# A change to a kernel

A Trainium2 kernel in Tile. Each change is traced through the code before it is run; then its result is given, and at the end why.

## The inputs

From the reference program:

~~~python
D_MODEL = 1024
BATCH = 1
SEQ = 512
DEPTH = 1
N_GROUPS_A = 8
GROUP_DIM_A = 64
WIDTH_A = N_GROUPS_A * GROUP_DIM_A
CHUNK = 128
N_HEADS_B = 8
HEAD_DIM_B = 64
WIDTH_B = N_HEADS_B * HEAD_DIM_B
MOBA_BLOCK = 256
MOBA_TOPK = 3
Q_BLOCK = 64
ROPE_THETA = 10000.0
D_FF = 2816
CONV_WIDTH = 3
DEEPNORM_ALPHA = (2.0 * DEPTH) ** 0.25
DEEPNORM_BETA = (8.0 * DEPTH) ** -0.25
LN_EPS = 1e-5
PROJ_WIDTH = 2 * WIDTH_A + 3 * WIDTH_B + 2 * D_MODEL
kernel_name = "hybrid_sgu_moba_convffn_deepnorm"
_first_inputs = setup_inputs
_narrow_inputs = setup_inputs
~~~

The reference program's inputs, by name, type and shape:

~~~text
x: float32 [1, 512, 1024]
w_in: float32 [1, 1024, 4608]
b_gate: float32 [1, 2048]
sgu_ln_g: float32 [1, 512]
sgu_ln_b: float32 [1, 512]
w_spatial: float32 [1, 8, 128, 128]
b_spatial: float32 [1, 8, 128]
w_branch_a: float32 [1, 512, 1024]
w_branch_b: float32 [1, 512, 1024]
w_out: float32 [1, 1024, 1024]
ln1_g: float32 [1, 1024]
ln1_b: float32 [1, 1024]
w_up: float32 [1, 1024, 5632]
conv_w: float32 [1, 3, 5632]
conv_b: float32 [1, 5632]
w_down: float32 [1, 2816, 1024]
ln2_g: float32 [1, 1024]
ln2_b: float32 [1, 1024]
~~~

## The kernel

This version passes the check below. Lines that stand in the diff are not repeated here, as marked.

~~~python
# ... lines 1 to 4 stand in the diff
from concourse import mybir
from concourse._compat import with_exitstack
from concourse.masks import make_identity
F32 = mybir.dt.float32
F32R = mybir.dt.float32r
AF = mybir.ActivationFunctionType
ALU = mybir.AluOpType
AX = mybir.AxisListType
P = 128
S = 512
TT = S // P
D = 1024
KT = D // P
W = 512
NG = 8
NH = 8
HD = 64
HP = NH // 2
FF = 2816
NP = FF // P
ALPHA = float(2.0 ** 0.25)
EPS = 1e-5
THETA = 10000.0
# ... lines 28 to 33 stand in the diff
C_OUT = C_BRANCH + 8
C_UP = C_OUT + 8
C_DOWN = C_UP + 2 * NP
N_CHUNKS = C_DOWN + 22
@with_exitstack
def decoder_layer(ctx: ExitStack, tc: tile.TileContext, wts, xT, x, rope, wsp, par, sgu_gb, ln_gb, out):
    nc = tc.nc
    ctx.enter_context(tc.manual_schedule())
    const = ctx.enter_context(tc.tile_pool(name="const", bufs=1))
    big = ctx.enter_context(tc.tile_pool(name="big", bufs=17))
    ring = ctx.enter_context(tc.tile_pool(name="ring", bufs=SPLIT_BUFS))
    raws = ctx.enter_context(tc.tile_pool(name="raws", bufs=RAW_BUFS))
# ... lines 46 to 72 stand in the diff
            i = state["split"]
            issue(i + 1)
            if i in resident:
                t = unit([P, 2, CH], F32R, f"res{i}")
                h, l = t[:, 0], t[:, 1]
            else:
                h = ring.tile([P, CH], F32R, tag="wh", name=f"wh{i}")
                l = ring.tile([P, CH], F32R, tag="wl", name=f"wl{i}")
            split(h, l, raw.pop(i))
            whl[i] = (h, l)
            state["split"] += 1
            issue(i + 1 + RAW_BUFS)
    def chunk(i, ahead=3):
        split_to(i + ahead)
        return whl.pop(i)
    def mm3(ps, wh, wl, ah, al, w_moving, start, stop):
        if w_moving:
            nc.tensor.matmul(ps, ah, wh, start=start, stop=False)
            nc.tensor.matmul(ps, ah, wl, start=False, stop=False)
            nc.tensor.matmul(ps, al, wh, start=False, stop=stop)
        else:
            nc.tensor.matmul(ps, wh, ah, start=start, stop=False)
            nc.tensor.matmul(ps, wh, al, start=False, stop=False)
            nc.tensor.matmul(ps, wl, ah, start=False, stop=stop)
    def hl_tiles(name, n):
        ts = [unit([P, 2, 2, 512], F32R, f"{name}{i}") for i in range(n)]
# ... lines 99 to 155 stand in the diff
        r = t2.tile([P, NH, HD], F32, tag="t2", name=f"{name}r{t}")
        m = t2.tile([P, NH, HD], F32, tag="t2", name=f"{name}m{t}")
        nc.vector.tensor_mul(m[:, :, 0:32], pv[:, :, 32:64], sinT[:, None, 0:32].to_broadcast([P, NH, 32]))
        nc.vector.tensor_mul(m[:, :, 32:64], pv[:, :, 0:32], sinT[:, None, 32:64].to_broadcast([P, NH, 32]))
# ... lines 160 to 284 stand in the diff
    mt, mh, ml = hl_tiles("m", KT // 2)
    for f in range(KT):
        h, l = chunk(C_BRANCH + f)
# ... lines 288 to 294 stand in the diff
            c = slice((4 + k) * P, (5 + k) * P)
            mm3(pb, h[:, c], l[:, c], ybh(k), ybl(k), False, k == 0, k == 3)
        nc.vector.tensor_mul(ga, pa, ga)
        nc.vector.tensor_mul(gb, pb, gb)
        nc.vector.tensor_add(ga, ga, gb)
        split(mh(f), ml(f), ga)
        if f == 2:
# ... lines 302 to 427 stand in the diff
def _tok_chunks(w):
    r = _rows(w, 512)
    nb, _, kt, _ = r.shape
    return r.reshape(nb, P, kt // 2, 2, 512).transpose(0, 2, 1, 3, 4).reshape(-1, P, CH)
def _feat_chunks(w):
    return _rows(w, P).reshape(-1, P, w.shape[0])
def _rope_tables():
    half = HD // 2
    inv = np.float32(THETA) ** (-np.arange(half, dtype=np.float32) / np.float32(half))
    ang = np.arange(S, dtype=np.float32)[:, None] * inv[None, :].astype(np.float32)
    cos, sin = np.cos(ang), np.sin(ang)
    cc = np.concatenate([cos, cos], 1)
    ss = np.concatenate([-sin, sin], 1)
    sc = np.float32(HD ** -0.5)
    t = np.stack([cc * sc, ss * sc, cc, ss]).astype(np.float32)
    return np.ascontiguousarray(t.reshape(4, TT, P, HD).transpose(2, 0, 1, 3))
def kernel(**inputs):
    import concourse.bacc as bacc
    from concourse.bass_utils import run_bass_kernel_spmd
    a = {k: np.asarray(v) for k, v in inputs.items()}
    w_in = a["w_in"][0]
    cuts = np.cumsum([0, W, W, W, W, W, D, D])
    uA, vA, qB, kB, vB, gA, gB = (w_in[:, cuts[i]:cuts[i + 1]] for i in range(7))
    up = a["w_up"][0]
    up = _feat_chunks(up).reshape(2, NP, P, CH).transpose(1, 0, 2, 3).reshape(-1, P, CH)
    br = np.concatenate([_feat_chunks(a["w_branch_a"][0]), _feat_chunks(a["w_branch_b"][0])], axis=2)
    wts = np.concatenate([_tok_chunks(kB), _tok_chunks(qB), _tok_chunks(vA), _tok_chunks(uA), _tok_chunks(vB),
                          _feat_chunks(gA), _feat_chunks(gB), br, _tok_chunks(a["w_out"][0]), up,
                          _tok_chunks(a["w_down"][0])])
    x = a["x"][0]
    col = lambda v: v.reshape(-1, P).T
    par = np.concatenate([col(a["b_gate"][0]), a["b_spatial"][0].T,
                          *(col(a["conv_w"][0, k]) for k in range(3)), col(a["conv_b"][0]),
                          np.zeros((P, 8), np.float32)], axis=1)
    feeds = {
        "wts": wts,
        "xT": x.T.reshape(KT, P, S).transpose(1, 0, 2),
        "x": x.reshape(TT, P, D).transpose(1, 0, 2),
        "rope": _rope_tables(),
        "wsp": a["w_spatial"][0].transpose(2, 0, 1),
        "par": par,
        "sgu_gb": np.concatenate([a["sgu_ln_g"][0], a["sgu_ln_b"][0]]),
        "ln_gb": np.stack([np.concatenate([a["ln1_g"][0], a["ln1_b"][0]]),
                           np.concatenate([a["ln2_g"][0], a["ln2_b"][0]])]),
    }
    feeds = {k: np.ascontiguousarray(v) for k, v in feeds.items()}
    nc = bacc.Bacc("TRN2", target_bir_lowering=False, num_devices=1)
    aps = [nc.dram_tensor(k, v.shape, mybir.dt.from_np(v.dtype), kind="ExternalInput").ap() for k, v in feeds.items()]
    o = nc.dram_tensor("y", (S, D), F32, kind="ExternalOutput").ap()
    with tile.TileContext(nc) as tc:
        decoder_layer(tc, *aps, o)
    r = run_bass_kernel_spmd(nc, [feeds], core_ids=[0])
    return r.results[0]["y"].reshape(1, S, D)
~~~

## The check

Each version is built for the chip and then run in the instruction-level simulator with its race detector on. The run must end, and the outputs must be finite and agree with the reference within bounds. A version can fail by a data race, a semaphore race, a deadlock, NaN or inf, wrong values, a read of memory that it has not written, or a refusal by the build. The simulator fills memory that was never written with NaN and refuses most reads of bytes that still belong to an earlier tile. Tile gives a tile its slot at its first write; tiles of one tag take their slots in the order in which the code first writes them, while other ready work may be reordered; a deadlock over slots is found when the kernel is built.

## Change 1, to the kernel above

~~~diff
--- before.py
+++ after.py
@@ -1,4 +1,6 @@
+from collections import deque
 from contextlib import ExitStack
+from functools import partial
 import numpy as np
 import concourse.bass as bass
 import concourse.tile as tile
@@ -28,6 +30,7 @@
 CH = 1024
 RAW_BUFS = 3
 SPLIT_BUFS = 3
+WAKE = 16
 N_TOK = 5
 C_GATE = 4 * N_TOK
 C_BRANCH = C_GATE + 16
@@ -46,27 +49,52 @@
     t4 = ctx.enter_context(tc.tile_pool(name="t4", bufs=4))
     t2 = ctx.enter_context(tc.tile_pool(name="t2", bufs=3))
     small = ctx.enter_context(tc.tile_pool(name="small", bufs=4))
-    pacc = ctx.enter_context(tc.tile_pool(name="pacc", bufs=4, space=bass.MemoryType.PSUM))
-    pw2 = ctx.enter_context(tc.tile_pool(name="pw2", bufs=2, space=bass.MemoryType.PSUM))
+    psum = ctx.enter_context(tc.tile_pool(name="psum", bufs=1, space=bass.MemoryType.PSUM))
     def unit(shape, dt, name):
         return big.tile(shape, dt, tag="u", name=name)
-    def acc(name):
-        return pacc.tile([P, 512], F32, tag="acc", name=name)
-    def w2(name):
-        return pw2.tile([P, 2, 512], F32, tag="w2", name=name)
+    def bank(i, name):
+        return psum.tile([P, 512], F32, tag=f"bank{i}", name=name)
     def f32(ap):
         return ap.bitcast(F32)
     def split(hi, lo, src):
         nc.scalar.activation(hi, src, AF.Copy)
         nc.vector.tensor_sub(lo, src, f32(hi))
+    fill = deque()
+    def tick(n=1):
+        for _ in range(min(n, len(fill))):
+            fill.popleft()()
+    def flush():
+        tick(len(fill))
+    prm = const.tile([P, 208], F32, name="prm")
+    bg = prm[:, 0:16]
+    bs = prm[:, 16:24]
+    cw = prm[:, 24:24 + 132].rearrange("p (k f) -> p k f", k=3)
+    cb = prm[:, 156:200]
+    lnp = const.tile([P, 2, D], F32, name="lnp")
+    tabs = unit([P, 2, 4, 4, 64], F32, "tabs")
+    sgb = tabs[:, 1].rearrange("p a b c -> p (a b c)")
+    wt = unit([P, 2, NG, P], F32, "wt")
     raw, whl = {}, {}
     state = {"dma": 0, "split": 0}
-    resident = set(range(C_OUT + 4, C_OUT + 8)) | set(range(N_CHUNKS - 4, N_CHUNKS))
+    resident = set(range(C_OUT + 4, C_OUT + 8)) | {C_UP + 3} | set(range(N_CHUNKS - 4, N_CHUNKS))
+    with_chunk = {
+        5: lambda: nc.sync.dma_start(tabs[:, 0], rope),
+        8: lambda: nc.sync.dma_start(sgb, sgu_gb.partition_broadcast(P)),
+        9: lambda: nc.sync.dma_start(wt[:, 0], wsp),
+        10: lambda: nc.sync.dma_start(prm, par),
+    }
     def issue(n):
         while state["dma"] < min(n, N_CHUNKS):
             i = state["dma"]
             raw[i] = raws.tile([P, CH], F32, tag="raw", name=f"raw{i}")
-            nc.sync.dma_start(raw[i], wts[i])
+            if i == 0:
+                for kk in range(2):
+                    c = slice(kk * 512, (kk + 1) * 512)
+                    nc.sync.dma_start(raw[i][:, c], wts[i][:, c])
+            else:
+                nc.sync.dma_start(raw[i], wts[i])
+            if i in with_chunk:
+                with_chunk[i]()
             state["dma"] += 1
     def split_to(n):
         while state["split"] < min(n, N_CHUNKS):
@@ -99,57 +127,68 @@
         hi = lambda k: ts[k // 2][:, k % 2, 0]
         lo = lambda k: ts[k // 2][:, k % 2, 1]
         return ts, hi, lo
-    xs, xh, xl = hl_tiles("xT", KT // 2)
-    xraw = []
-    for i in range(KT // 2):
-        r = t4.tile([P, 2, 512], F32, tag="t4", name=f"xr{i}")
-        nc.scalar.dma_start(r, xT[:, 2 * i:2 * i + 2])
-        xraw.append(r)
-    issue(RAW_BUFS)
     ident = const.tile([P, P], F32, name="ident")
     make_identity(nc, ident)
+    wake = bank(7, "wake")
+    for i in range(WAKE):
+        nc.tensor.matmul(wake[:, 0:P], ident, ident, start=True, stop=True)
+    xs, xh, xl = hl_tiles("xT", KT // 2)
+    xraw = [t4.tile([P, 2, 512], F32, tag="t4", name=f"xr{i}") for i in range(KT // 2)]
+    nc.scalar.dma_start(xraw[0][:, 0], xT[:, 0])
+    issue(1)
+    nc.scalar.dma_start(xraw[0][:, 1], xT[:, 1])
+    for i in range(1, KT // 2):
+        nc.sync.dma_start(xraw[i], xT[:, 2 * i:2 * i + 2])
+        issue(min(i + 1, RAW_BUFS))
+    issue(RAW_BUFS)
     mask = const.tile([P, P], F32, name="mask")
     nc.gpsimd.memset(mask, 0.0)
     nc.gpsimd.affine_select(mask, mask, pattern=[[-1, P]], compare_op=ALU.is_ge, fill=-3.0e38,
                             base=0, channel_multiplier=1)
     mhalf = const.tile([P, TT], F32, name="mhalf")
     nc.gpsimd.memset(mhalf, -0.5)
-    tabs = unit([P, 2, 4, 4, 64], F32, "tabs")
-    nc.gpsimd.dma_start(tabs[:, 0], rope)
-    nc.gpsimd.dma_start(tabs[:, 1].rearrange("p a b c -> p (a b c)"), sgu_gb.partition_broadcast(P))
-    sgb = tabs[:, 1].rearrange("p a b c -> p (a b c)")
-    wt = unit([P, 2, NG, P], F32, "wt")
-    nc.gpsimd.dma_start(wt[:, 0], wsp)
-    prm = const.tile([P, 208], F32, name="prm")
-    nc.gpsimd.dma_start(prm, par)
-    bg = prm[:, 0:16]
-    bs = prm[:, 16:24]
-    cw = prm[:, 24:24 + 132].rearrange("p (k f) -> p k f", k=3)
-    cb = prm[:, 156:200]
-    lnp = const.tile([P, 2, D], F32, name="lnp")
-    nc.gpsimd.affine_select(wt[:, 1], wt[:, 0], pattern=[[0, NG], [1, P]], compare_op=ALU.is_ge, fill=0.0,
-                            base=0, channel_multiplier=-1)
-    def proj_block(b, banks):
+    def first_splits():
+        h = ring.tile([P, CH], F32R, tag="wh", name="wh0")
+        l = ring.tile([P, CH], F32R, tag="wl", name="wl0")
+        r = raw.pop(0)
+        for kk in range(2):
+            c = slice(kk * 512, (kk + 1) * 512)
+            nc.scalar.activation(xh(kk), xraw[0][:, kk], AF.Copy)
+            nc.vector.tensor_copy(h[:, c], r[:, c])
+            nc.vector.tensor_sub(l[:, c], r[:, c], f32(h[:, c]))
+            nc.vector.tensor_sub(xl(kk), xraw[0][:, kk], f32(xh(kk)))
+        whl[0] = (h, l)
+        state["split"] = 1
+        issue(1 + RAW_BUFS)
+    def proj_block(b, banks, hooks, done=None):
         for j in range(4):
             if b == 0:
                 if j == 0:
-                    split(xs[0][:, :, 0], xs[0][:, :, 1], xraw[0])
-                    split_to(1)
-                    split(xs[1][:, :, 0], xs[1][:, :, 1], xraw[1])
-                elif j + 1 < 4:
+                    first_splits()
+                if j + 1 < 4:
                     split(xs[j + 1][:, :, 0], xs[j + 1][:, :, 1], xraw[j + 1])
-            h, l = chunk(4 * b + j)
-            for kk in range(2):
+            h, l = chunk(4 * b + j, 2 if b == 0 and j < 2 else 3)
+            if j in hooks:
+                hooks[j]()
+            tok = lambda t: slice(t * P, (t + 1) * P)
+            wc = lambda kk: slice(kk * 512, (kk + 1) * 512)
+            if b == 0 and j == 0:
+                for a, w in ((xh, h), (xh, l), (xl, h)):
+                    for t in range(TT):
+                        nc.tensor.matmul(banks[t], a(0)[:, tok(t)], w[:, wc(0)], start=(a is xh and w is h), stop=False)
+            for i in range(2 * TT):
+                kk, t = (i // TT, i % TT) if j < 3 else (i % 2, i // 2)
                 k = 2 * j + kk
-                for t in range(TT):
-                    tok = slice(t * P, (t + 1) * P)
-                    mm3(banks[t], h[:, kk * 512:(kk + 1) * 512], l[:, kk * 512:(kk + 1) * 512],
-                        xh(k)[:, tok], xl(k)[:, tok], True, k == 0, k == KT - 1)
-    def acc_banks(name):
-        return [acc(f"{name}{t}") for t in range(TT)]
-    def w2_banks(name):
-        a, b = w2(name + "a"), w2(name + "b")
-        return [a[:, 0], a[:, 1], b[:, 0], b[:, 1]]
+                if b == 0 and k == 0:
+                    continue
+                mm3(banks[t], h[:, wc(kk)], l[:, wc(kk)], xh(k)[:, tok(t)], xl(k)[:, tok(t)], True,
+                    k == 0, k == KT - 1)
+                tick()
+                if k == KT - 1 and done:
+                    done(t)
+        flush()
+    def banks_of(name, ids):
+        return [bank(i, f"{name}{t}") for t, i in enumerate(ids)]
     def rope_tile(ps, t, which, name):
         cosT, sinT = tabs[:, 0, 2 * which, t], tabs[:, 0, 2 * which + 1, t]
         pv = ps.rearrange("p (h d) -> p h d", h=NH)
@@ -160,125 +199,161 @@
         nc.vector.tensor_mul(r, pv, cosT[:, None, :].to_broadcast([P, NH, HD]))
         nc.vector.tensor_add(r, r, m)
         return r
-    def head_transpose(r, t, ps, dst):
+    def head_transpose(r, t, b, name, dst):
         rv = r.rearrange("p (a s) d -> p a (s d)", a=HP)
-        pv = ps.rearrange("p (a k) -> p a k", a=HP)
-        for hp in range(HP):
-            nc.tensor.transpose(pv[:, hp], rv[:, hp], ident)
-        nc.scalar.activation(dst[:, :, t * P:(t + 1) * P], pv, AF.Copy)
-    kb = acc_banks("k")
-    proj_block(0, kb)
-    kT = unit([P, HP, S], F32, "kT")
-    for t in range(TT):
-        r = rope_tile(kb[t], t, 1, "k")
-        head_transpose(r, t, acc(f"kt{t}"), kT)
-    qb = w2_banks("q")
-    proj_block(1, qb)
-    qT = unit([P, HP, S], F32, "qT")
-    for t in range(TT):
-        r = rope_tile(qb[t], t, 0, "q")
-        head_transpose(r, t, acc(f"qt{t}"), qT)
-    va = acc_banks("va")
-    proj_block(2, va)
-    vg = unit([P, TT, W], F32, "vg")
-    mv = small.tile([P, TT, 2], F32, tag="mv", name="mvA")
-    rs = small.tile([P, TT], F32, tag="rs", name="rsA")
-    for t in range(TT):
-        nc.scalar.activation(vg[:, t], va[t], AF.Gelu)
-        st = small.tile([P, 6], F32, tag="st", name=f"stA{t}")
-        nc.vector.bn_stats(st, vg[:, t])
-        nc.vector.bn_aggr(mv[:, t], st)
-    nc.vector.tensor_scalar(rs, mv[:, :, 1], EPS, None, op0=ALU.add)
-    nc.gpsimd.tensor_tensor(rs, rs, mhalf, op=ALU.pow)
-    for t in range(TT):
-        nc.vector.scalar_tensor_tensor(vg[:, t], vg[:, t], mv[:, t, 0:1], sgb[:, 0:W], op0=ALU.subtract, op1=ALU.mult)
-        nc.vector.scalar_tensor_tensor(vg[:, t], vg[:, t], rs[:, t:t + 1], sgb[:, W:2 * W], op0=ALU.mult, op1=ALU.add)
-    ua = w2_banks("ua")
-    proj_block(3, ua)
-    u = unit([P, TT, W], F32, "u")
-    for t in range(TT):
-        nc.scalar.activation(u[:, t], ua[t], AF.Gelu)
-    vb = acc_banks("vb")
-    proj_block(4, vb)
-    v = unit([P, TT, W], F32, "v")
-    for t in range(TT):
-        nc.scalar.activation(v[:, t], vb[t], AF.Copy)
-    for half in range(2):
-        ps = w2(f"sg{half}")
-        for i in range(4):
-            g = 4 * half + i
-            o = ps[:, i // 2, (i % 2) * 256:(i % 2) * 256 + 256].rearrange("p (c d) -> p c d", c=TT)
-            nc.tensor.matmul(o, wt[:, 1, g], vg[:, :, g * 64:(g + 1) * 64], start=True, stop=True)
-        for i in range(4):
-            g = 4 * half + i
-            o = ps[:, i // 2, (i % 2) * 256:(i % 2) * 256 + 256].rearrange("p (c d) -> p c d", c=TT)
-            uu = u[:, :, g * 64:(g + 1) * 64]
-            nc.vector.scalar_tensor_tensor(uu, o, bs[:, g:g + 1], uu, op0=ALU.add, op1=ALU.mult)
-    ya, yah, yal = hl_tiles("yA", 2)
-    for i in range(2):
-        ps = w2(f"yt{i}")
-        for a in range(2):
-            for t in range(TT):
-                nc.tensor.transpose(ps[:, a, t * P:(t + 1) * P], u[:, t, (2 * i + a) * P:(2 * i + a + 1) * P], ident)
-        split(ya[i][:, :, 0], ya[i][:, :, 1], ps)
-    gt = [unit([P, 4, 512], F32, f"gt{i}") for i in range(4)]
-    yb, ybh, ybl = hl_tiles("yB", 2)
+        got = {}
+        def one(hp):
+            if hp == 0:
+                got["ps"] = bank(b, name).rearrange("p (a k) -> p a k", a=HP)
+            nc.tensor.transpose(got["ps"][:, hp], rv[:, hp], ident)
+            if hp == HP - 1:
+                nc.scalar.activation(dst[:, :, t * P:(t + 1) * P], got["ps"], AF.Copy)
+        fill.extend(partial(one, hp) for hp in range(HP))
+    def rope_hooks(src, which, name, dst, b0):
+        r = {}
+        def ropes(ts):
+            for t in ts:
+                r[t] = rope_tile(src[t], t, which, name)
+        def transposes(ts):
+            for t in ts:
+                head_transpose(r[t], t, b0 + t % 2, f"{name}t{t}", dst)
+        def hook2():
+            flush()
+            ropes((2, 3))
+        return {0: lambda: ropes((0, 1)), 1: lambda: transposes((0, 1)), 2: hook2, 3: lambda: transposes((2, 3))}
     units = [(hp, t) for hp in range(HP) for t in range(TT)]
-    live = {}
-    Y = {}
-    def qk(n):
+    live, Y = {}, {}
+    def qk(n, b0):
         hp, t = units[n]
         N = (t + 1) * P
-        sc = w2(f"s{n}")
-        for s in range(2):
+        sc = [bank(b0 + s, f"s{n}_{s}") for s in range(2)]
+        nm = small.tile([P, 2], F32, tag="nm", name=f"nm{n}")
+        sm = small.tile([P, 2], F32, tag="sm", name=f"sm{n}")
+        pr = t4.tile([P, 2, 512], F32, tag="t4", name=f"p{n}")
+        def head(s):
             hs = slice(s * 64, s * 64 + 64)
-            nc.tensor.matmul(sc[:, s, :N], qT[hs, hp, t * P:(t + 1) * P], kT[hs, hp, :N], start=True, stop=True)
-        nc.vector.tensor_add(sc[:, :, N - P:N], sc[:, :, N - P:N], mask[:, None, :].to_broadcast([P, 2, P]))
-        nm = small.tile([P, 2], F32, tag="nm", name=f"nm{n}")
-        nc.vector.tensor_reduce(nm, sc[:, :, :N], axis=AX.X, op=ALU.max, negate=True)
-        pr = t4.tile([P, 2, 512], F32, tag="t4", name=f"p{n}")
-        sm = small.tile([P, 2], F32, tag="sm", name=f"sm{n}")
-        for s in range(2):
-            nc.scalar.activation(pr[:, s, :N], sc[:, s, :N], AF.Exp, bias=nm[:, s:s + 1], accum_out=sm[:, s:s + 1])
-        rc = small.tile([P, 2], F32, tag="rc", name=f"rc{n}")
-        nc.vector.reciprocal(rc, sm)
-        for s in range(2):
-            nc.vector.tensor_scalar(pr[:, s, :N], pr[:, s, :N], rc[:, s:s + 1], None, op0=ALU.mult)
-        live[n] = pr
-    def pt(n):
+            nc.tensor.matmul(sc[s][:, :N], qT[hs, hp, t * P:(t + 1) * P], kT[hs, hp, :N], start=True, stop=True)
+            nc.vector.tensor_add(sc[s][:, N - P:N], sc[s][:, N - P:N], mask)
+            nc.vector.tensor_reduce(nm[:, s:s + 1], sc[s][:, :N], axis=AX.X, op=ALU.max, negate=True)
+            nc.scalar.activation(pr[:, s, :N], sc[s][:, :N], AF.Exp, bias=nm[:, s:s + 1], accum_out=sm[:, s:s + 1])
+            if s == 1:
+                rc = small.tile([P, 2], F32, tag="rc", name=f"rc{n}")
+                nc.vector.reciprocal(rc, sm)
+                for i in range(2):
+                    nc.vector.tensor_scalar(pr[:, i, :N], pr[:, i, :N], rc[:, i:i + 1], None, op0=ALU.mult)
+                live[n] = pr
+        return [partial(head, 0), partial(head, 1)]
+    def pt(n, b0):
         hp, t = units[n]
         N = (t + 1) * P
-        pr = live.pop(n)
-        ps = w2(f"tp{n}")
-        for s in range(2):
-            for k in range(t + 1):
-                nc.tensor.transpose(ps[:, s, k * P:(k + 1) * P], pr[:, s, k * P:(k + 1) * P], ident)
-        tr = t4.tile([P, 2, 512], F32, tag="t4", name=f"pt{n}")
-        nc.scalar.activation(tr[:, :, :N], ps[:, :, :N], AF.Copy)
-        live[n] = tr
+        got = {}
+        def one(k):
+            if k == 0:
+                got["ps"] = [bank(b0 + s, f"tp{n}_{s}") for s in range(2)]
+            ps, pr = got["ps"], live[n]
+            for s in range(2):
+                nc.tensor.transpose(ps[s][:, k * P:(k + 1) * P], pr[:, s, k * P:(k + 1) * P], ident)
+            if k == t:
+                tr = t4.tile([P, 2, 512], F32, tag="t4", name=f"pt{n}")
+                for s in range(2):
+                    nc.scalar.activation(tr[:, s, :N], ps[s][:, :N], AF.Copy)
+                live[n] = tr
+        return [partial(one, k) for k in range(t + 1)]
     def av(n):
         hp, t = units[n]
-        tr = live.pop(n)
-        if t == 0:
-            Y[hp] = acc(f"Y{hp}")
-        for k in range(t + 1):
+        def one(k):
+            if t == 0:
+                Y[hp] = bank(2 + hp % 2, f"Y{hp}")
+            tr = live[n]
             for s in range(2):
                 nc.tensor.matmul(Y[hp][s * 64:s * 64 + 64, t * P:(t + 1) * P],
                                  v[:, k, (2 * hp + s) * 64:(2 * hp + s) * 64 + 64], tr[:, s, k * P:(k + 1) * P],
                                  start=(k == 0), stop=(k == t))
-        if t == TT - 1:
-            split(ybh(hp), ybl(hp), Y.pop(hp))
-    qk(0)
+            if k == t:
+                live.pop(n)
+                if t == TT - 1:
+                    split(ybh(hp), ybl(hp), Y.pop(hp))
+        return [partial(one, k) for k in range(t + 1)]
+    kb = banks_of("k", (0, 1, 2, 3))
+    proj_block(0, kb, {})
+    nc.gpsimd.affine_select(wt[:, 1], wt[:, 0], pattern=[[0, NG], [1, P]], compare_op=ALU.is_ge, fill=0.0,
+                            base=0, channel_multiplier=-1)
+    kT = unit([P, HP, S], F32, "kT")
+    qb = banks_of("q", (4, 5, 6, 7))
+    proj_block(1, qb, rope_hooks(kb, 1, "k", kT, 0))
+    qT = unit([P, HP, S], F32, "qT")
+    va = banks_of("va", (2, 3, 0, 1))
+    proj_block(2, va, rope_hooks(qb, 0, "q", qT, 4))
+    vg = unit([P, TT, W], F32, "vg")
+    def v_norm():
+        mv = small.tile([P, TT, 2], F32, tag="mv", name="mvA")
+        rs = small.tile([P, TT], F32, tag="rs", name="rsA")
+        for t in range(TT):
+            nc.scalar.activation(vg[:, t], va[t], AF.Gelu)
+            st = small.tile([P, 6], F32, tag="st", name=f"stA{t}")
+            nc.vector.bn_stats(st, vg[:, t])
+            nc.vector.bn_aggr(mv[:, t], st)
+        nc.vector.tensor_scalar(rs, mv[:, :, 1], EPS, None, op0=ALU.add)
+        nc.gpsimd.tensor_tensor(rs, rs, mhalf, op=ALU.pow)
+        for t in range(TT):
+            nc.vector.scalar_tensor_tensor(vg[:, t], vg[:, t], mv[:, t, 0:1], sgb[:, 0:W],
+                                           op0=ALU.subtract, op1=ALU.mult)
+            nc.vector.scalar_tensor_tensor(vg[:, t], vg[:, t], rs[:, t:t + 1], sgb[:, W:2 * W],
+                                           op0=ALU.mult, op1=ALU.add)
+    ua = banks_of("ua", (6, 7, 4, 5))
+    proj_block(3, ua, {0: v_norm, 1: lambda: fill.extend(qk(0, 0)),
+                       2: lambda: fill.extend(pt(0, 2) + qk(1, 0))})
+    u = unit([P, TT, W], F32, "u")
+    ya, yah, yal = hl_tiles("yA", 2)
+    def u_gelu():
+        for t in range(TT):
+            nc.scalar.activation(u[:, t], ua[t], AF.Gelu)
+    def mix(i):
+        ps = bank((6, 7, 4, 5)[i], f"sg{i}")
+        for a in range(2):
+            g = 2 * i + a
+            o = ps[:, a * 256:(a + 1) * 256].rearrange("p (c d) -> p c d", c=TT)
+            nc.tensor.matmul(o, wt[:, 1, g], vg[:, :, g * 64:(g + 1) * 64], start=True, stop=True)
+        for a in range(2):
+            g = 2 * i + a
+            o = ps[:, a * 256:(a + 1) * 256].rearrange("p (c d) -> p c d", c=TT)
+            uu = u[:, :, g * 64:(g + 1) * 64]
+            nc.vector.scalar_tensor_tensor(uu, o, bs[:, g:g + 1], uu, op0=ALU.add, op1=ALU.mult)
+    yt = {}
+    def ya_transpose(k, half):
+        if half == 0:
+            yt[k] = bank((4, 5, 6, 7)[k], f"yt{k}")
+        for t in (2 * half, 2 * half + 1):
+            nc.tensor.transpose(yt[k][:, t * P:(t + 1) * P], u[:, t, k * P:(k + 1) * P], ident)
+        if half == 1:
+            split(yah(k), yal(k), yt.pop(k))
+    vb = banks_of("vb", (2, 3, 0, 1))
+    v = unit([P, TT, W], F32, "v")
+    def v_copy(t):
+        if t < 2:
+            nc.vector.tensor_copy(v[:, t], vb[t])
+        else:
+            nc.scalar.activation(v[:, t], vb[t], AF.Copy)
+    proj_block(4, vb, {0: u_gelu, 1: lambda: fill.extend(partial(mix, i) for i in range(4)),
+                       2: lambda: fill.extend(partial(ya_transpose, i // 2, i % 2) for i in range(8))}, v_copy)
+    gt = [unit([P, 4, 512], F32, f"gt{i}") for i in range(4)]
+    yb, ybh, ybl = hl_tiles("yB", 2)
     for n in range(16):
         h, l = chunk(C_GATE + n)
-        ps = acc(f"g{n}")
+        ps = bank(n % 2, f"g{n}")
+        slots = [[] for _ in range(KT)]
+        if n + 2 < 16:
+            for i, f in enumerate(qk(n + 2, 4)):
+                slots[i].append(f)
+        if n + 1 < 16:
+            for i, f in enumerate(pt(n + 1, 6)):
+                slots[2 + i].append(f)
+        for i, f in enumerate(av(n)):
+            slots[2 + i].append(f)
         for k in range(KT):
-            if k == 3:
-                pt(n)
-            if k == 5 and n + 1 < 16:
-                qk(n + 1)
             mm3(ps, h[:, k * P:(k + 1) * P], l[:, k * P:(k + 1) * P], xh(k), xl(k), False, k == 0, k == KT - 1)
-        av(n)
+            for f in slots[k]:
+                f()
         nc.scalar.activation(gt[n // 4][:, n % 4], ps, AF.Identity, bias=bg[:, n:n + 1])
     xres = unit([P, 2, D], F32, "x01"), unit([P, 2, D], F32, "x23")
     xt = lambda t: xres[t // 2][:, t % 2]
@@ -288,7 +363,7 @@
         ga, gb = gt[f // 4][:, f % 4], gt[2 + f // 4][:, f % 4]
         nc.scalar.activation(ga, ga, AF.Sigmoid)
         nc.scalar.activation(gb, gb, AF.Sigmoid)
-        pa, pb = acc(f"ba{f}"), acc(f"bb{f}")
+        pa, pb = bank(4 + 2 * (f % 2), f"ba{f}"), bank(5 + 2 * (f % 2), f"bb{f}")
         for k in range(4):
             mm3(pa, h[:, k * P:(k + 1) * P], l[:, k * P:(k + 1) * P], yah(k), yal(k), False, k == 0, k == 3)
         for k in range(4):
@@ -302,126 +377,148 @@
             for i in range(2):
                 nc.gpsimd.dma_start(xres[i], x[:, 2 * i:2 * i + 2])
             nc.gpsimd.dma_start(lnp.rearrange("p a d -> p (a d)"), ln_gb[0].partition_broadcast(P))
-    def tok_half(first, n_k, banks, ah, al, k0=0):
+    def tok_half(first, n_k, banks, ah, al, stop=True):
         for j in range(n_k // 2):
             h, l = chunk(first + j)
-            for kk in range(2):
-                k = k0 + 2 * j + kk
+            for i in range(2 * TT):
+                kk, t = (i // TT, i % TT) if 2 * j + 2 < n_k else (i % 2, i // 2)
+                k = 2 * j + kk
                 c = slice(kk * 512, (kk + 1) * 512)
-                for t in range(TT):
-                    tok = slice(t * P, (t + 1) * P)
-                    yield (k, t, h[:, c], l[:, c], ah(k)[:, tok], al(k)[:, tok], banks[t])
-    def residual(t, ps, half):
-        c = slice(half * 512, (half + 1) * 512)
-        nc.vector.scalar_tensor_tensor(xt(t)[:, c], xt(t)[:, c], ALPHA, ps, op0=ALU.mult, op1=ALU.add)
-    def stats(t, half, st):
-        nc.vector.bn_stats(st[:, half], xt(t)[:, half * 512:(half + 1) * 512])
-    def norm(t, st, i):
+                tok = slice(t * P, (t + 1) * P)
+                mm3(banks[t], h[:, c], l[:, c], ah(k)[:, tok], al(k)[:, tok], True, k == 0, stop and k == n_k - 1)
+                tick()
+    def residual(t, ps, lo, hi):
+        nc.vector.scalar_tensor_tensor(xt(t)[:, lo:hi], xt(t)[:, lo:hi], ALPHA, ps, op0=ALU.mult, op1=ALU.add)
+    def stats(t, st, i, lo, hi):
+        nc.vector.bn_stats(st[:, i], xt(t)[:, lo:hi])
+    def norm(t, st, i, quick):
         mv = small.tile([P, 2], F32, tag="mvl", name=f"mv{i}{t}")
         rs = small.tile([P, 1], F32, tag="rsl", name=f"rs{i}{t}")
         nc.vector.bn_aggr(mv, st.rearrange("p a b -> p (a b)"))
         nc.vector.tensor_scalar(rs, mv[:, 1:2], EPS, None, op0=ALU.add)
         nc.gpsimd.tensor_tensor(rs, rs, mhalf[:, 0:1], op=ALU.pow)
-        for half in range(2):
-            c = slice(half * 512, (half + 1) * 512)
+        halves = slice(0, 512), slice(512, 1024)
+        for c in halves:
             nc.vector.scalar_tensor_tensor(xt(t)[:, c], xt(t)[:, c], mv[:, 0:1], lnp[:, 0, c],
                                            op0=ALU.subtract, op1=ALU.mult)
-        for half in range(2):
-            c = slice(half * 512, (half + 1) * 512)
-            nc.vector.scalar_tensor_tensor(xt(t)[:, c], xt(t)[:, c], rs, lnp[:, 1, c],
-                                           op0=ALU.mult, op1=ALU.add)
-    b0 = w2_banks("o0")
-    for k, t, h, l, ah, al, ps in tok_half(C_OUT, KT, b0, mh, ml):
-        mm3(ps, h, l, ah, al, True, k == 0, k == KT - 1)
+        for c in halves:
+            if quick:
+                nc.vector.scalar_tensor_tensor(xt(t)[:, c], xt(t)[:, c], rs, lnp[:, 1, c], op0=ALU.mult, op1=ALU.add)
+            else:
+                nc.scalar.activation(xt(t)[:, c], xt(t)[:, c], AF.Copy, scale=rs)
+                nc.gpsimd.tensor_add(xt(t)[:, c], xt(t)[:, c], lnp[:, 1, c])
+    b0 = banks_of("o0", (0, 1, 2, 3))
+    tok_half(C_OUT, KT, b0, mh, ml)
     split_to(C_OUT + 8)
     sts = [small.tile([P, 2, 6], F32, tag="sts", name=f"st1{t}") for t in range(TT)]
     for t in range(TT):
-        residual(t, b0[t], 0)
-        stats(t, 0, sts[t])
+        residual(t, b0[t], 0, 512)
+        stats(t, sts[t], 0, 0, 512)
     res = [whl.pop(C_OUT + 4 + j) for j in range(4)]
     x1, x1h, x1l = hl_tiles("x1T", KT // 2)
     def x1_transpose(t):
         tok = slice(t * P, (t + 1) * P)
-        ps = w2(f"xt{t}")
-        pv = ps.rearrange("p a (b k) -> p (a b) k", b=4)
-        for k in range(KT):
-            nc.tensor.transpose(pv[:, k], xt(t)[:, k * P:(k + 1) * P], ident)
-        for i in range(KT // 2):
-            split(x1[i][:, :, 0, tok], x1[i][:, :, 1, tok], pv[:, 2 * i:2 * i + 2])
+        got = {}
+        def one(k):
+            if k % 4 == 0:
+                got["ps"] = bank(2 * (t % 2) + k // 4, f"xt{t}_{k // 4}").rearrange("p (b k) -> p b k", b=4)
+            nc.tensor.transpose(got["ps"][:, k % 4], xt(t)[:, k * P:(k + 1) * P], ident)
+            if k % 2 == 1:
+                i = k // 2
+                split(x1[i][:, :, 0, tok], x1[i][:, :, 1, tok], got["ps"][:, k % 4 - 1:k % 4 + 1])
+        fill.extend(partial(one, k) for k in range(KT))
     for t in range(TT):
         tok = slice(t * P, (t + 1) * P)
-        ps = acc(f"o1{t}")
+        ps = bank(4 + t, f"o1{t}")
+        if t >= 2:
+            x1_transpose(t - 2)
         for k in range(KT):
             h, l = res[k // 2]
             c = slice((k % 2) * 512, (k % 2) * 512 + 512)
             mm3(ps, h[:, c], l[:, c], mh(k)[:, tok], ml(k)[:, tok], True, k == 0, k == KT - 1)
-            if k == KT - 1 and t > 0:
-                x1_transpose(t - 1)
-        residual(t, ps, 1)
-        stats(t, 1, sts[t])
-        norm(t, sts[t], 0)
+            tick()
+        flush()
+        residual(t, ps, 512, 1024)
+        stats(t, sts[t], 1, 512, 1024)
+        norm(t, sts[t], 0, t == TT - 1)
+        if t < 3:
+            split_to(C_UP + 1 + t)
     ft, fh, fl = hl_tiles("f", NP // 2)
     def conv_ffn_tail(j, ps):
         ac = t4.tile([P, 2, 512], F32, tag="t4", name=f"cv{j}")
         for s in range(2):
             f = s * NP + j
-            nc.scalar.activation(ac[:, s], ps[:, s], AF.Identity, bias=cb[:, f:f + 1], scale=cw[:, 2, f:f + 1])
+            nc.scalar.activation(ac[:, s], ps[s], AF.Identity, bias=cb[:, f:f + 1], scale=cw[:, 2, f:f + 1])
         for s in range(2):
             f = s * NP + j
             for tap, sh in ((1, 1), (0, 2)):
-                nc.vector.scalar_tensor_tensor(ac[:, s, sh:], ps[:, s, :S - sh], cw[:, tap, f:f + 1], ac[:, s, sh:],
+                nc.vector.scalar_tensor_tensor(ac[:, s, sh:], ps[s][:, :S - sh], cw[:, tap, f:f + 1], ac[:, s, sh:],
                                                op0=ALU.mult, op1=ALU.add)
         nc.scalar.activation(ac[:, 0], ac[:, 0], AF.Gelu)
         nc.vector.tensor_mul(ac[:, 1], ac[:, 0], ac[:, 1])
         split(fh(j), fl(j), ac[:, 1])
-    for j in range(NP):
-        ps = w2(f"up{j}")
-        if j == 0:
-            ha, hg = chunk(C_UP, 3), chunk(C_UP + 1, 2)
-            for s, (h, l) in enumerate((ha, hg)):
-                for k in range(KT):
-                    c = slice(k * P, (k + 1) * P)
-                    mm3(ps[:, s, :384], h[:, c], l[:, c], x1h(k)[:, :384], x1l(k)[:, :384], False, k == 0, k == KT - 1)
-            x1_transpose(TT - 1)
-            for s, (h, l) in enumerate((ha, hg)):
-                for k in range(KT):
-                    c = slice(k * P, (k + 1) * P)
-                    mm3(ps[:, s, 384:], h[:, c], l[:, c], x1h(k)[:, 384:], x1l(k)[:, 384:], False, k == 0, k == KT - 1)
-        else:
+    def up_banks(j):
+        b = (4, 6, 0, 2)[j % 4]
+        return [bank(b + s, f"up{j}_{s}") for s in range(2)]
+    def up_part(ps, h, l, lo, hi):
+        for k in range(KT):
+            c = slice(k * P, (k + 1) * P)
+            mm3(ps[:, lo:hi], h[:, c], l[:, c], x1h(k)[:, lo:hi], x1l(k)[:, lo:hi], False, k == 0, k == KT - 1)
+            tick()
+    split_to(C_UP + 4)
+    first = [whl.pop(C_UP + i) for i in range(4)]
+    up01 = [up_banks(0), up_banks(1)]
+    for part in range(2):
+        for j in range(2):
+            if part == 0:
+                x1_transpose(2 + j)
             for s in range(2):
-                h, l = chunk(C_UP + 2 * j + s)
-                for k in range(KT):
-                    c = slice(k * P, (k + 1) * P)
-                    mm3(ps[:, s], h[:, c], l[:, c], x1h(k), x1l(k), False, k == 0, k == KT - 1)
-                if s == 0:
-                    conv_ffn_tail(j - 1, prev)
+                up_part(up01[j][s], *first[2 * j + s], part * 256, part * 256 + 256)
+            flush()
+            if part == 1 and j == 0:
+                conv_ffn_tail(0, up01[0])
+    prev = up01[1]
+    for j in range(2, NP):
+        ps = up_banks(j)
+        for s in range(2):
+            up_part(ps[s], *chunk(C_UP + 2 * j + s), 0, S)
+            if s == 0:
+                conv_ffn_tail(j - 1, prev)
         prev = ps
+    split_to(C_DOWN + 2)
     conv_ffn_tail(NP - 1, prev)
     nc.gpsimd.dma_start(lnp.rearrange("p a d -> p (a d)"), ln_gb[1].partition_broadcast(P))
-    b0 = acc_banks("d0")
-    for k, t, h, l, ah, al, ps in tok_half(C_DOWN, NP, b0, fh, fl):
-        mm3(ps, h, l, ah, al, True, k == 0, k == NP - 1)
+    b0 = banks_of("d0", (0, 1, 2, 3))
+    tok_half(C_DOWN, NP, b0, fh, fl)
     split_to(C_DOWN + 13)
-    sts = [small.tile([P, 2, 6], F32, tag="sts", name=f"st2{t}") for t in range(TT)]
+    sts = [small.tile([P, 4, 6], F32, tag="sts2", name=f"st2{t}") for t in range(TT)]
     for t in range(TT):
-        residual(t, b0[t], 0)
-        stats(t, 0, sts[t])
-    b1 = w2_banks("d1")
-    for k, t, h, l, ah, al, ps in tok_half(C_DOWN + 11, NP - 8, b1, fh, fl):
-        mm3(ps, h, l, ah, al, True, k == 0, False)
+        residual(t, b0[t], 0, 512)
+        for i in range(2):
+            stats(t, sts[t], i, 256 * i, 256 * i + 256)
+    b1 = banks_of("d1", (4, 5, 6, 7))
+    tok_half(C_DOWN + 11, NP - 8, b1, fh, fl, False)
     split_to(N_CHUNKS)
     res = [whl.pop(N_CHUNKS - 4 + j) for j in range(4)]
     for t in range(TT):
         tok = slice(t * P, (t + 1) * P)
-        for j in range(8):
-            k = NP - 8 + j
-            h, l = res[j // 2]
-            c = slice((j % 2) * 512, (j % 2) * 512 + 512)
-            mm3(b1[t], h[:, c], l[:, c], fh(k)[:, tok], fl(k)[:, tok], True, False, j == 7)
-        residual(t, b1[t], 1)
-        stats(t, 1, sts[t])
-        norm(t, sts[t], 1)
-        nc.sync.dma_start(out[t * P:(t + 1) * P, :], xt(t))
+        parts = ((0, 512),) if t < TT - 1 else ((0, 256), (256, 512))
+        for lo, hi in parts:
+            for j in range(8):
+                k = NP - 8 + j
+                h, l = res[j // 2]
+                c = slice((j % 2) * 512 + lo, (j % 2) * 512 + hi)
+                mm3(b1[t][:, lo:hi], h[:, c], l[:, c], fh(k)[:, tok], fl(k)[:, tok], True, False, j == 7)
+            residual(t, b1[t][:, lo:hi], 512 + lo, 512 + hi)
+            for i in range(2 + lo // 256, 2 + hi // 256):
+                stats(t, sts[t], i, 256 * i, 256 * i + 256)
+        norm(t, sts[t], 1, t == TT - 1)
+        if t < TT - 1:
+            nc.sync.dma_start(out[t * P:(t + 1) * P, :], xt(t))
+        else:
+            for i, eng in enumerate((nc.sync, nc.scalar)):
+                c = slice(i * 512, i * 512 + 512)
+                eng.dma_start(out[t * P:(t + 1) * P, c], xt(t)[:, c])
 def _rows(w, cols):
     K, n = w.shape
     return np.ascontiguousarray(w.reshape(K // P, P, n // cols, cols).transpose(2, 1, 0, 3))
~~~

### Trace

1. Hunks, in order.
 - Imports `deque` and `partial`; constant `WAKE = 16`.
 - PSUM pools `pacc` and `pw2` become one pool, `bufs=1`, with tags `bank0` to `bank7`.
 - New `fill`, `tick` and `flush`. `prm`, `lnp`, `tabs` and `wt` are created early.
 - `C_UP + 3` becomes resident. `with_chunk` ties the DMAs of rope, `sgb`, `wt[:, 0]` and `prm` to chunks 5, 8, 9 and 10.
 - `issue` splits chunk 0 into two DMAs and calls the `with_chunk` entries.
 - Wake matmuls use bank 7; the xT loads move mostly to the sync queue; `first_splits` is added.
 - `proj_block` gets hooks, `tick` and `done`. The `affine_select` on `wt` moves to after `proj_block(0, ...)`.
 - Transposes, qk, pt and av become queued pieces on named banks.
 - The gate loop uses slots, the branch loop banks 4 to 7; output, up and down get new banks, part widths and final stores.

2. PSUM space. Each bank tile is `[P, 512]` F32 = 2048 bytes, one bank. Eight tags with one buffer each fill the 8 banks exactly.

3. Wake. `make_identity(nc, ident)` precedes the 16 matmuls, each with `start=True, stop=True` into columns 0 to 127 of bank 7. Nobody reads `wake`. The next owner, `q3`, begins with a start matmul and may take the bank after the last wake matmul.

4. First loads. `issue(1)` gives raw0; the loop over i = 1, 2, 3 calls `issue(2)`, `issue(3)`, `issue(3)`. The DMA count is 3 and `raws` holds 3. All four `xr` tiles are written, xr0 in two halves. `first_splits` reads raw0 and `xraw[0]` only, and writes both halves of h, l, xh and xl for k = 0 and 1. It then sets split = 1 and calls `issue(4)`; raw3 takes raw0's slot after raw0's last read.

5. First block arithmetic. For j = 0 the three products `(xh, h), (xh, l), (xl, h)` run over four banks for k = 0, with start only on the first pair, so each bank starts once. The loop then skips k = 0 and runs k = 1 without start. For j = 3, kk = i % 2 and t = i // 2 reach k = 6 then 7 per bank, and k = 7 stops. All 8 k values are covered.

6. The counter of issued DMAs decides when each `with_chunk` entry is emitted, so it is run by hand through block 0. In `split_to`, `i = state["split"]` is taken before the increment, and the trip ends in `issue(i + 1 + RAW_BUFS)`, that is `issue(i + 4)`.
 - j = 0: `chunk(0, 2)` is `split_to(2)`: i = 1, `issue(5)`, raws 0 to 4.
 - j = 1: `chunk(1, 2)` is `split_to(3)`: i = 2, `issue(6)`, raws 0 to 5. Entry 5 fires: rope into `tabs[:, 0]`.
 - j = 2: `chunk(2, 3)` is `split_to(5)`: i = 3 and 4, `issue(7)`, `issue(8)`, raws 0 to 7.
 - j = 3: `chunk(3, 3)` is `split_to(6)`: i = 5, `issue(9)`. The loop runs while `state["dma"] < 9`, so the last index is 8. Entry 8 fires: `sgb`.
 After block 0, raws 0 to 8 are issued. Index 9 is not.

7. Who writes `wt[:, 0]`? The only writer is `9: lambda: nc.sync.dma_start(wt[:, 0], wsp)`; the old `nc.gpsimd.dma_start(wt[:, 0], wsp)` is removed. It is emitted inside `issue` for i = 9, reached by `issue(10)`. That needs split i = 6, which is `chunk(4, 3)` at j = 0 of `proj_block(1, ...)`.

8. Who reads it first? Directly after `proj_block(0, kb, {})` stands `nc.gpsimd.affine_select(wt[:, 1], wt[:, 0], ...)`. Does anything between call `issue` or `split_to`? The end of `proj_block` is `flush()` with an empty `fill`; hooks are `{}` and `done` is None. Nothing does. The read of `wt[:, 0]` is therefore traced one chunk before its only write.

9. Could the ordering be repaired by dependency tracking? The read comes first in the code, so the later DMA is a write after a read and is held behind `affine_select`, not before it. The DMA cannot supply the data. `wt` receives its slot at its first write, which is this instruction's own write of `wt[:, 1]`; up to then the "u" tag has given slots to the four xT tiles and `tabs`, so `wt` gets the sixth of 17, never used before. Its first half is unwritten memory, NaN in the simulator. The predicate keeps in_ values for part of the 128 columns of each group, so NaN would go on into `wt[:, 1]` and then into `mix`. The read itself is the first event.

10. The other delayed loads. Rope is emitted in block 0, before `ropes` in block 1. `sgb` is emitted in block 0, before `v_norm` in block 3. `prm` (entry 10) is emitted by `issue(11)`, split i = 7, at chunk 5 in block 1; its first read is `bs` in `mix` during block 4. These hold.

11. Bank order in blocks 1 to 4. K banks 0 and 1 are read by `ropes((0, 1))` before transposes reuse them; `hook2` flushes, then reads banks 2 and 3. `va` takes (2, 3, 0, 1) after that. `qk(0, 0)` takes banks 0 and 1 after `v_norm` has read `va[2]` and `va[3]`; `pt(0, 2)` follows on 2 and 3. `ua` is on (6, 7, 4, 5), read in `u_gelu` before `mix` reuses them. The four `mix` pieces drain in the 8 ticks of j = 1, before the `yt` pieces.

12. Gate loop, n = 0: g0 is on bank 0, `qk(2, 4)` on 4 and 5, `pt(1, 6)` on 6 and 7, Y[0] on bank 2 after `v_copy(0)`. At n = 15 there is no further qk or pt. Y[1] is on bank 3. Each prior reader is earlier in the code. No deadlock of slots appears here.

13. Tail. In `up01`, banks 4 to 7 and then 0 to 3 are used. Transposes for tokens 2 and 3 run in part 0 on banks 0 to 3 and are flushed before part 1 reads columns 256 to 511. The last token's two column ranges cover 0 to 512, and `sts2` fills 4 records. Nothing here precedes step 8.

14. Weighing. The fault of steps 6 to 9 is certain on every schedule, because the code order puts the only write of `wt[:, 0]` after its reader. It is met early, before the second projection. NaN in the output would be its consequence, but the first failure is the read of never-written memory by `affine_select`. The forecast is a failure as a read of unwritten data, with NaN as the alternative way it may be reported.

Verdict before the run: it reads memory that it has not written, or goes out of bounds (chance of passing: 3 in 100).

### Result

The version read memory that it had not written, or went out of bounds.

~~~text
RuntimeError: Attempt to read data for sbuf tensor wt_84 (id: 9) accessed memory that's uninitialized
~~~

## Why change 1 failed

Another version passed the same check. Against the failing version (the hunks that bear on the fault; 4 others are left out):

~~~diff
--- before.py
+++ after.py
@@ -276,11 +278,11 @@
         return [partial(one, k) for k in range(t + 1)]
     kb = banks_of("k", (0, 1, 2, 3))
     proj_block(0, kb, {})
-    nc.gpsimd.affine_select(wt[:, 1], wt[:, 0], pattern=[[0, NG], [1, P]], compare_op=ALU.is_ge, fill=0.0,
-                            base=0, channel_multiplier=-1)
     kT = unit([P, HP, S], F32, "kT")
     qb = banks_of("q", (4, 5, 6, 7))
     proj_block(1, qb, rope_hooks(kb, 1, "k", kT, 0))
+    nc.gpsimd.affine_select(wt[:, 1], wt[:, 0], pattern=[[0, NG], [1, P]], compare_op=ALU.is_ge, fill=0.0,
+                            base=0, channel_multiplier=-1)
     qT = unit([P, HP, S], F32, "qT")
     va = banks_of("va", (2, 3, 0, 1))
     proj_block(2, va, rope_hooks(qb, 0, "q", qT, 4))
~~~

The only write of `wt[:, 0]` is `9: lambda: nc.sync.dma_start(wt[:, 0], wsp)`, emitted when `issue` reaches index 9. In `proj_block(0, kb, {})` the last chunk call is `chunk(3, 3)`, so `split_to(6)`; its last trip has i = 5 and ends in `issue(5 + 1 + 3)`, that is `issue(9)`, whose last index is 8. Index 9 needs `issue(10)`, reached by `chunk(4, 3)` in block 1. Between the two stands `nc.gpsimd.affine_select(wt[:, 1], wt[:, 0], ...)`. It therefore comes before the load in code order, and the load can only be ordered behind it, as a write after a read. The message names tensor `wt_84` as uninitialized.

In the first kernel `nc.gpsimd.dma_start(wt[:, 0], wsp)` stood above the `affine_select`, so the dependency ran the right way.

The repair moves the `affine_select` below `proj_block(1, ...)`. By then `chunk(7, 3)` has run `issue(13)`, so entry 9 is emitted first. That is a cure. The rule, a write must precede its read in the code for it to be ordered so, follows from dependencies being tracked in code order; the message agrees with it but does not state it.

A chip would be harmed too, as the code settles: the spatial weights would be built from whatever SBUF held (not run).

The trace in hindsight. The forecast was right. Steps 6 to 8 decided it, and the count recomputes: `issue(5)`, `issue(6)`, `issue(8)`, `issue(9)`, last index 8. One step is false. Step 13: "In `up01`, banks 4 to 7 and then 0 to 3 are used"; `up01` holds `up_banks(0)` and `up_banks(1)`, banks 4 to 7, while 0 to 3 carry the transposes there and later `up_banks(2)` and `up_banks(3)`. This does not touch the verdict. Four hunks of the passing version are not printed, so its pass supports steps 10 to 12 only as far as those hunks leave the delayed loads and the named banks alone, and for the simulator only. No second fault was named.

To carry over. When a load is moved out of line into a callback tied to a chunk counter, run the counter to the first reader of the loaded bytes and confirm that the callback's index has been issued before that line.
